# A change to a kernel

A Trainium2 kernel in Tile. Each change is traced through the code before it is run; then its result is given, and at the end why.

## The inputs

From the reference program:

~~~python
D_MODEL = 2048
BATCH = 1
SEQ = 256
DEPTH = 2
DEC_BATCH = 8
DEC_SEQ = 8
PAST_LEN = 2048
PAGE_SIZE = 128
N_MIXERS = 2
N_CONV_LAYERS = (DEPTH + 1) // 2
N_ATTN_LAYERS = DEPTH // 2
CONV_WIDTH = 31
CONV_STATE = CONV_WIDTH - 1
WINDOWS = (128, 512, 2048)
DILATIONS = (1, 4, 16)
N_GROUPS = 3
HEAD_DIM = 128
HEADS_PER_GROUP = D_MODEL // (2 * HEAD_DIM)
GROUP_WIDTH = HEADS_PER_GROUP * HEAD_DIM
QKV_WIDTH = N_GROUPS * 3 * GROUP_WIDTH
D_FF = 4 * D_MODEL
RMS_EPS = 1e-6
LN_EPS = 1e-5
NEG_INF = -1e30
SCALE = HEAD_DIM ** -0.5
kernel_name = "conformer_conv_dilated_swa_hybrid_step"
_first_inputs = setup_inputs
_narrow_inputs = setup_inputs
~~~

The reference program's inputs, by name, type and shape:

~~~text
x_prompt: float32 [1, 256, 2048]
x_sample: float32 [8, 8, 2048]
state_conv: float32 [1, 8, 30, 2048]
cache_kv_w128: float32 [1, 8, 128, 2, 8, 128]
cache_kv_w512: float32 [1, 8, 512, 2, 8, 128]
cache_kv_w2048: float32 [1, 8, 2048, 2, 8, 128]
norm_mix: float32 [2, 2048]
norm_mlp: float32 [2, 2048]
norm_final: float32 [2048]
conv_w_pw1: float32 [1, 2048, 4096]
conv_b_pw1: float32 [1, 4096]
conv_w_dw: float32 [1, 31, 2048]
conv_b_dw: float32 [1, 2048]
conv_ln_g: float32 [1, 2048]
conv_ln_b: float32 [1, 2048]
conv_w_pw2: float32 [1, 2048, 2048]
conv_b_pw2: float32 [1, 2048]
attn_w_qkv: float32 [1, 2048, 9216]
attn_w_o: float32 [1, 1024, 2048]
mlp_w1: float32 [2, 2048, 8192]
mlp_w2: float32 [2, 8192, 2048]
~~~

## The kernel

This version passes the check below. Parts that the changes do not touch are left out, as marked.

~~~python
from contextlib import ExitStack
import concourse.bass as bass
import concourse.tile as tile
from concourse import mybir
from concourse._compat import with_exitstack
import concourse._compat as _compat
def _warn_once_fixed(msg, *args, **kwargs):
    kwargs.pop("level", None)
    pass
_compat.warn_once_per_call_stack = _warn_once_fixed
_compat.log.warn_once_per_call_stack = _warn_once_fixed
try:
    import concourse.bass as _b
    _b.log.warn_once_per_call_stack = _warn_once_fixed
except Exception:
    pass
F32 = mybir.dt.float32
F32R = mybir.dt.float32r
BF = mybir.dt.bfloat16
AF = mybir.ActivationFunctionType
OP = mybir.AluOpType
AX = mybir.AxisListType
D = 2048
KB = D // 128
SEQ = 256
NB = 8
NS = 8
T = SEQ + NB * NS
H = 8
G = 3
CW = 31
HALO = CW - 1
SEG = HALO + 8
NSEG = T // 8
RMS_EPS = 1e-6
LN_EPS = 1e-5
NEG = -1e30
SCALE = 128 ** -0.5
WINDOWS = (128, 512, 2048)
DILATIONS = (1, 4, 16)
NKEY = 1664
NNEW = 192
HA = 6
V_MIX = (0, 16)
V_MLP = (32, 48)
V_FIN = 64
V_BPW1 = 80
V_BDW = 112
V_LNG = 128
V_LNB = 144
V_BPW2 = 160
V_N = 176
C_ID = 0
C_I2 = 128
C_SEL = 192
C_MN = 200
C_N = C_MN + NNEW
B_ID = 0
B_MS = 128
B_MP = B_MS + NKEY
B_N = B_MP + 1152
CV_TAPS = {14: (11, 12), 15: (12, 12)}
@with_exitstack
def decoder_step(ctx: ExitStack, tc: tile.TileContext, I, O):
    nc = tc.nc
    pe, act, dve, pool, sp = nc.tensor, nc.scalar, nc.vector, nc.gpsimd, nc.sync
    consts = ctx.enter_context(tc.tile_pool(name="consts", bufs=1))
    rings = ctx.enter_context(tc.tile_pool(name="rings", bufs=3))
    small = ctx.enter_context(tc.tile_pool(name="small", bufs=2))
    big = ctx.enter_context(tc.tile_pool(name="big", bufs=1))
    tmps = [tc.tile_pool(name="tmp", bufs=2)]
    tmp = tmps[0].__enter__()
    psum = ctx.enter_context(tc.tile_pool(name="psum", bufs=3, space=bass.MemoryType.PSUM))
    x = consts.tile([128, KB, T], F32, name="x")
    vecs = consts.tile([128, V_N], F32, name="vecs")
    act.dma_start(vecs[:, :V_BPW1], I["vecs"][:, :V_BPW1])
    ones = consts.tile([128, 128], F32, name="ones")
    pool.memset(ones, 1.0)
    cst = consts.tile([128, C_N], F32, name="cst")
    ident = cst[:, C_ID:C_ID + 128]
    i2 = cst[:, C_I2:C_I2 + 64]
    sel = cst[:, C_SEL:C_SEL + 8]
    def vec(o):
        return vecs[:, o:o + 1]
    def mm_tile():
        return psum.tile([128, 512], F32, name="mm", bufs=3)
    def s_tile():
        return psum.tile([128, 512], F32, name="s", bufs=3)
    def o_tile():
        return psum.tile([128, 1024], F32, name="o", bufs=1)
    def load(src, units=16):
        raw = rings.tile([128, 2048], F32, name="raw", bufs=4)
        sp.dma_start(raw[:, :units * 128], src)
        return raw
    def split(raw, u0, units):
        n = units * 128
        wh = rings.tile([128, 1024], F32R, name="wh", bufs=4)
        wl = rings.tile([128, 1024], F32R, name="wl", bufs=4)
        r = raw[:, u0 * 128:u0 * 128 + n]
        act.activation(wh[:, :n], r, AF.Copy)
        dve.tensor_sub(wl[:, :n], r, wh[:, :n])
        return wh, wl
    class Chunk:
        def __init__(self, src, units=16):
            self.raw, self.units, self.parts = load(src, units), units, {}
        def part(self, p):
            if p not in self.parts:
                self.parts[p] = split(self.raw, 8 * p, min(8, self.units - 8 * p))
            return self.parts[p]
        def __getitem__(self, u):
            wh, wl = self.part(u // 8)
            c = (u % 8) * 128
            return wh[:, c:c + 128], wl[:, c:c + 128]
    def mm3(ps, w, xh, xl, start, stop):
        wh, wl = w
        pe.matmul(ps, wh, xh, start=start, stop=False)
        pe.matmul(ps, wh, xl, start=False, stop=False)
        pe.matmul(ps, wl, xh, start=False, stop=stop)
    def split_in(hi, lo, src, scale=None):
        if scale is None:
            act.activation(hi, src, AF.Copy)
            dve.tensor_sub(lo, src, hi)
        else:
            act.activation(hi, src, AF.Copy, scale=scale)
            dve.scalar_tensor_tensor(lo, src, scale, hi, op0=OP.mult, op1=OP.subtract)
    tiny = consts.tile([128, 2], F32, name="tiny")
    def rsqrt(out, v, after=None, temps=None):
        if after is not None:
            act.activation(tiny[:, 0:1], after, AF.Sqrt)
        s, y = temps or (tmp.tile([128, T], F32, name="q", bufs=2) for _ in range(2))
        act.activation(s, v, AF.Sqrt)
        if after is not None:
            act.activation(tiny[:, 1:2], s[:, :1], AF.Sigmoid)
        dve.reciprocal(y, s)
        dve.tensor_mul(s, y, y)
        dve.scalar_tensor_tensor(s, s, -0.5, v, op0=OP.mult, op1=OP.mult)
        dve.scalar_tensor_tensor(out, s, 1.5, y, op0=OP.add, op1=OP.mult)
    def tokens(acc, n, eps):
        ps = s_tile()
        rs = small.tile([128, 4, 4], F32, name="rs", bufs=1)
        v, y, u, w = (rs[:, i, :3] for i in range(4))
        dve.memset(rs, 1.0)
        for i in range(3):
            m = min(128, T - 128 * i)
            pe.matmul(ps[:m, i:i + 1], acc[:, 128 * i:128 * i + m], ones[:, :1], start=True, stop=True)
        dve.tensor_scalar(rs[:, 0, :2], ps[:, :2], 1.0 / n, eps, op0=OP.mult, op1=OP.add)
        dve.tensor_scalar(rs[:64, 0, 2:3], ps[:64, 2:3], 1.0 / n, eps, op0=OP.mult, op1=OP.add)
        act.activation(u, v, AF.Sqrt)
        dve.reciprocal(y, u)
        dve.tensor_mul(u, y, y)
        dve.scalar_tensor_tensor(w, u, -0.5, v, op0=OP.mult, op1=OP.mult)
        dve.scalar_tensor_tensor(u, w, 1.5, y, op0=OP.add, op1=OP.mult)
        dg = tmp.tile([128, T], F32, name="q", bufs=2)
        for i in range(3):
            m = min(128, T - 128 * i)
            dve.tensor_scalar(dg[:m, 128 * i:128 * i + m], ident[:m, :m], u[:m, i:i + 1], None, op0=OP.mult)
        pr = s_tile()
        for i in range(3):
            m = min(128, T - 128 * i)
            pe.matmul(pr[:, 128 * i:128 * i + m], ones[:m], dg[:m, 128 * i:128 * i + m], start=True, stop=True)
        return pr[:, :T]
    class Norm:
        def __init__(self, gain):
            self.gain = gain
            self.acc = small.tile([128, T], F32, name="acc", bufs=1)
            self.n = 0
        def add(self, kb, sq=None):
            if self.n == 0:
                act.activation(self.acc, x[:, kb], AF.Square)
            else:
                if sq is None:
                    sq = tmp.tile([128, T], F32, name="sq", bufs=2)
                act.activation(sq, x[:, kb], AF.Square)
                dve.tensor_add(self.acc, self.acc, sq)
            self.n += 1
        def split(self, kb, hi, lo):
            split_in(hi[:, kb], lo[:, kb], x[:, kb], vec(self.gain + kb))
        def finish(self, temps=None):
            ps = s_tile()
            pe.matmul(ps[:, :T], ones, self.acc, start=True, stop=True)
            v, *rest = temps or [tmp.tile([128, T], F32, name="sg", bufs=2)]
            dve.tensor_scalar(v, ps[:, :T], 1.0 / D, RMS_EPS, op0=OP.mult, op1=OP.add)
            self.r = small.tile([128, T], F32, name="r", bufs=1)
            rsqrt(self.r, v, temps=rest)
    def weave(a, b):
        i = j = 0
        while i < len(a) or j < len(b):
            if j * len(a) <= i * len(b) and j < len(b) or i == len(a):
                b[j]()
                j += 1
            else:
                a[i]()
                i += 1
    if True:
        xh = big.tile([128, KB, T], F32R, name="bh")
        xl = big.tile([128, KB, T], F32R, name="bl")
        ah = big.tile([128, KB, T], F32R, name="ah")
        al = big.tile([128, KB, T], F32R, name="al")
        norm = Norm(V_MIX[0])
        act.activation(tiny[:, 0:1], ones[:, 0:1], AF.Sqrt)
        w0 = {}
        for q in range(8):
            if q == 2:
                w0[1] = Chunk(I["pw1"][1])
            if q == 6:
                w0[0] = Chunk(I["pw1"][0])
            sp.dma_start(x[:, 2 * q:2 * q + 2, :], I["xT"][:, 2 * q:2 * q + 2, :])
            for kb in (2 * q, 2 * q + 1):
                norm.split(kb, xh, xl)
                norm.add(kb)
        sp.dma_start(cst, I["cst"])
        sp.dma_start(vecs[:, V_BPW1:], I["vecs"][:, V_BPW1:])
        ps0 = {j: mm_tile()[:, :T] for j in (1, 0)}
        for j in (1, 0):
            for kt in range(KB):
                mm3(ps0[j], w0[j][kt], xh[:, kt], xl[:, kt], kt == 0, kt == KB - 1)
        pr = tokens(norm.acc, D, RMS_EPS)
        with tc.tile_pool(name="conv", bufs=1) as conv:
            w1 = {j: Chunk(I["pw1"][2 + j]) for j in (1, 0)}
            wdw = conv.tile([128, KB * CW], F32, name="wdw")
            sp.dma_start(wdw, I["wdw"])
            sts = {}
            def state(f):
                q = f // 4
                if q not in sts:
                    sts[q] = conv.tile([128, 4, NB * HALO], F32, name="st", bufs=2)
                    sp.dma_start(sts[q], I["st"][:, 4 * q:4 * q + 4])
                return sts[q][:, f % 4].rearrange("p (b r) -> p b r", b=NB)
            state(0)
            r0 = small.tile([128, T], F32, name="r", bufs=1)
            act.activation(r0, pr, AF.Copy)
            for kb in range(KB):
                t = conv.tile([128, T], F32, name="pacc", bufs=4)
# ... lines 234 to 236 left out
            d = big.tile([128, KB, T], F32, name="bh")
            stats = o_tile()
            gates = []
            negm = conv.tile([128, T], F32, name="negm")
            wbuf = big.tile([128, 3, NSEG, SEG], F32, name="bl")
            def glu_steps(f):
                box = {}
                def half(j, k):
                    def go():
                        if f == 0:
                            if k == 0:
                                box[j] = conv.tile([128, T], F32, name="pacc", bufs=4)
                                dve.tensor_mul(box[j], ps0[j], r0)
                            return
                        if f == 1 and k == 0:
                            box["w"] = w1[j]
                            box[j] = mm_tile()[:, :T]
                        elif k == 0:
                            box["w"] = Chunk(I["pw1"][2 * f + j])
                            box[j] = mm_tile()[:, :T]
                        for kt in range(8 * k, 8 * k + 8):
                            mm3(box[j], box["w"][kt], ah[:, kt], al[:, kt], kt == 0, kt == KB - 1)
                    return go
                def gate():
                    box["s"] = sg = tmp.tile([128, T], F32, name="sg", bufs=2)
                    gates.append(sg)
                    act.activation(sg, box[1], AF.Sigmoid, bias=vec(V_BPW1 + KB + f))
                def rest():
                    gl = conv.tile([128, HALO + T], F32, name="gl", bufs=2)
# ... lines 266 to 280 left out
            def dw(f, k):
                return wdw[:, f * CW + k:f * CW + k + 1]
            def seg(a):
                return a.rearrange("p (a b) -> p a b", b=8)
            def tap_steps(fs):
# ... lines 286 to 288 left out
                def win(f, k):
                    return wbuf[:, f % 3, :, k:k + 8]
                def begin():
                    for f in fs:
                        box[f] = s_tile()
                        box["p", f] = pa = conv.tile([128, T], F32, name="pacc", bufs=4)
                        act.activation(seg(pa), win(f, k_pool), AF.Identity, scale=dw(f, k_pool), bias=vec(V_BDW + f))
                        if n_pe:
                            box["pe"] = pt_ = mm_tile()
                            for i in range(n_pe):
                                dg = conv.tile([128, 128], F32, name="dg", bufs=8)
                                act.activation(dg, ident, AF.Copy, scale=dw(f, n_dve + i))
                                pe.matmul(seg(pt_[:, :T]), dg, win(f, n_dve + i), start=(i == 0), stop=(i == n_pe - 1))
                def pool_taps(i):
                    n = CW - k_pool - 1
                    for k in range(k_pool + 1 + n * i // n_dve, k_pool + 1 + n * (i + 1) // n_dve):
                        for f in fs:
                            pa = box["p", f]
                            pr_ = conv.tile([128, T], F32, name="prod", bufs=4)
                            act.activation(seg(pr_), win(f, k), AF.Copy, scale=dw(f, k))
                            pool.tensor_add(pa, pa, pr_)
                def tap(k):
                    def go():
                        pool_taps(k)
                        for f in fs:
                            a = seg(box[f][:, :T])
                            if k:
                                dve.scalar_tensor_tensor(a, win(f, k), dw(f, k), a, op0=OP.mult, op1=OP.add)
                            elif f < 2:
                                dve.tensor_scalar(a, win(f, k), dw(f, k), None, op0=OP.mult)
                            else:
                                dve.scalar_tensor_tensor(a, win(f, k), dw(f, k), seg(negm), op0=OP.mult, op1=OP.add)
                    return go
                def end():
                    for f in fs:
                        dve.tensor_add(d[:, f], box[f][:, :T], box["p", f])
                        if n_pe:
                            dve.tensor_add(d[:, f], box["pe"][:, :T], d[:, f])
                        if f == 0:
                            ps = s_tile()
                            pe.matmul(ps[:, :T], ones, d[:, 0], start=True, stop=True)
                            act.activation(negm, ps[:, :T], AF.Copy, scale=-1.0 / 128)
                        if f < 2:
                            dve.tensor_add(d[:, f], d[:, f], negm)
                        sq = tmp.tile([128, T], F32, name="sq", bufs=2)
                        act.activation(sq, d[:, f], AF.Square)
                        pe.matmul(stats[:, :T], ones, d[:, f], start=(f == 0), stop=(f == KB - 1))
                        pe.matmul(stats[:, 512:512 + T], ones, sq, start=(f == 0), stop=(f == KB - 1))
                return [begin] + [tap(k) for k in range(n_dve)] + [end]
            units = [[f, f + 1] for f in range(0, KB, 2)]
            prev = []
            for fs in units + [None]:
                main = [g for f in fs for g in glu_steps(f)] if fs else []
                weave(main, prev)
                prev = (tap_steps(fs) if fs[0] < KB - 2 else tap_steps(fs[:1]) + tap_steps(fs[1:])) if fs else []
        e1 = small.tile([128, T], F32, name="acc", bufs=1)
        v = tmp.tile([128, T], F32, name="sg", bufs=2)
        t = tmp.tile([128, T], F32, name="sq", bufs=2)
        act.activation(e1, stats[:, :T], AF.Copy, scale=1.0 / D)
        dve.tensor_scalar(v, stats[:, 512:512 + T], 1.0 / D, LN_EPS, op0=OP.mult, op1=OP.add)
        dve.tensor_mul(t, e1, e1)
        dve.tensor_sub(v, v, t)
        rstd = small.tile([128, T], F32, name="r", bufs=1)
        rsqrt(rstd, v, gates[-1][:, :1])
        dve.tensor_mul(e1, e1, rstd)
        for kb in range(KB):
            t = tmp.tile([128, T], F32, name="sq", bufs=2)
            sg = tmp.tile([128, T], F32, name="sg", bufs=2)
            dve.tensor_mul(d[:, kb], d[:, kb], rstd)
            pool.tensor_sub(d[:, kb], d[:, kb], e1)
            act.activation(sg, d[:, kb], AF.Sigmoid, scale=vec(V_LNG + kb), bias=vec(V_LNB + kb))
            act.activation(t, d[:, kb], AF.Identity, scale=vec(V_LNG + kb), bias=vec(V_LNB + kb))
            dve.tensor_mul(t, t, sg)
            split_in(ah[:, kb], al[:, kb], t)
        bh = big.tile([128, KB, T], F32R, name="bh")
        bl = big.tile([128, KB, T], F32R, name="bl")
        norm = Norm(V_MLP[0])
        def pw2_out(ob, ps):
            dve.scalar_tensor_tensor(x[:, ob], ps, vec(V_BPW2 + ob), x[:, ob], op0=OP.add, op1=OP.add)
            norm.split(ob, bh, bl)
            norm.add(ob)
        ps4 = [mm_tile()[:, :T] for _ in range(3)] + [s_tile()[:, :T]]
        for q in range(4):
            w = Chunk(I["pw2a"][q])
            for j in range(4):
                kt = 4 * q + j
                for ob in range(4):
                    mm3(ps4[ob], w[4 * j + ob], ah[:, kt], al[:, kt], kt == 0, kt == KB - 1)
        for ob in range(4):
            pw2_out(ob, ps4[ob])
        for ob in range(4, KB):
            w = Chunk(I["pw2b"][ob - 4])
            ps = mm_tile()[:, :T]
            for kt in range(KB):
                mm3(ps, w[kt], ah[:, kt], al[:, kt], kt == 0, kt == KB - 1)
            pw2_out(ob, ps)
    def product(src, hi, lo):
        w = Chunk(src)
        ps = mm_tile()[:, :T]
        for kt in range(KB):
            mm3(ps, w[kt], hi[:, kt], lo[:, kt], kt == 0, kt == KB - 1)
        return ps
    def mlp(layer, norm, done):
        hh = big.tile([128, KB, T], F32R, name="ah")
        hl = big.tile([128, KB, T], F32R, name="al")
        for hc in range(4):
            for ob in range(KB):
                ps = product(I[f"w1_{layer}"][hc * KB + ob], bh, bl)
                if hc == 0 and ob == 0:
                    norm.finish()
                t = tmp.tile([128, T], F32, name="sg", bufs=2)
                q = tmp.tile([128, T], F32, name="q", bufs=2)
                dve.scalar_tensor_tensor(t, ps, 0.0, norm.r, op0=OP.max, op1=OP.mult)
                act.activation(q, t, AF.Square)
                split_in(hh[:, ob], hl[:, ob], q)
            for ob in range(KB):
                ps = product(I[f"w2_{layer}"][hc, ob], hh, hl)
                dve.tensor_add(x[:, ob], x[:, ob], ps)
                if hc == 3:
                    done(ob)
    nxt = Norm(V_MIX[1])
    def done0(ob):
        nxt.split(ob, bh, bl)
        nxt.add(ob)
    mlp(0, norm, done0)
    norm = nxt
    tmps[0].__exit__(None, None, None)
    tmp = None
    with tc.tile_pool(name="attn", bufs=1) as ap:
        oo = big.tile([128, 2, H, T], F32R, name="ah")
        oh, ol = oo[:, 0], oo[:, 1]
        zz = big.tile([128, 3 * 1024 + 13 * 128], F32R, name="al")
        qpad = zz[:, :3072].rearrange("p (g b c) -> p g b c", g=3, b=NB)
        pt = zz[:, 3072:].rearrange("p (t c) -> p t c", t=13)
        dve.tensor_scalar(zz[:, :3072].rearrange("p (a b) -> p a b", b=128),
                          ones[:, None, :].to_broadcast([128, 24, 128]), 0.0, None, op0=OP.mult)
        cb = ap.tile([128, B_N], BF, name="cb")
        pool.dma_start(cb, I["cb"])
        idb = cb[:, B_ID:B_ID + 128]
        B = {}
        def diag(g, c):
            z = zz[:, g * 1024 + c:g * 1024 + c + 1]
            return bass.AP(tensor=z.tensor, offset=z.offset, ap=[list(z.ap[0]), [136, 8], [1, 8]])
        class Stream:
            AHEAD = 3
            def __init__(self):
                self.todo, self.later = [], []
            def add(self, pe_, post=None, chunk=None, part=0):
                self.todo.append((pe_, post, chunk, part))
            def run(self):
                halves = []
                for _, _, c, p in self.todo:
                    if c is not None and (c, p) not in halves:
                        halves.append((c, p))
                order = []
                for c, _ in halves:
                    if c not in order:
                        order.append(c)
                nload = nsplit = 0
                def loads(upto):
                    nonlocal nload
                    while nload < min(upto, len(order)):
                        order[nload].load()
                        nload += 1
                for pe_, post, c, p in self.todo:
                    need = halves.index((c, p)) if c is not None else nsplit - 1 - self.AHEAD
                    while nsplit < min(need + 1 + self.AHEAD, len(halves)):
                        k, q = halves[nsplit]
                        loads(order.index(k) + 1)
                        k.part(q)
                        loads(order.index(k) + (3 if q == k.parts_n - 1 else 2))
                        nsplit += 1
                    if pe_ is not None:
                        pe_()
                    last, self.later = self.later, ([post] if post is not None else [])
                    for f in last:
                        f()
                for f in self.later:
                    f()
        class Late:
            def __init__(self, src, units=16):
                self.src, self.units, self.parts, self.raw = src, units, {}, None
                self.parts_n = -(-units // 8)
            def load(self):
                self.raw = load(self.src, self.units)
            def part(self, p):
                if p not in self.parts:
                    self.parts[p] = split(self.raw, 8 * p, min(8, self.units - 8 * p))
                return self.parts[p]
            def __getitem__(self, u):
                wh, wl = self.part(u // 8)
                c = (u % 8) * 128
                return wh[:, c:c + 128], wl[:, c:c + 128]
        def softmax_tail(S, m, rows):
            l = small.tile([128, 1], F32, name="l")
            act.activation(S, S, AF.Exp, bias=m[:rows], accum_out=l[:rows])
            dve.reciprocal(l[:rows], l[:rows])
            dve.tensor_scalar(S, S, l[:rows], None, op0=OP.mult)
        def side(h):
            E = {}
            L = []
            def step(w, pe_, post=None, chunk=None, part=0):
                L.append((w, (pe_, post, chunk, part)))
            def v_t(g):
                def go():
                    if g == 0:
                        E["vn"] = ap.tile([128, 3, 3, 128], F32, name="vn")
                    v = B[h, 2, g]
                    E["vt", g] = ps = s_tile()
                    for kb in range(2):
                        pe.transpose(ps[:, kb * 128:kb * 128 + 128], v[:, kb * 128:kb * 128 + 128], ident)
                    pe.transpose(ps[:64, 256:384], v[:, SEQ:], ident)
                def post():
                    ps, vn = E["vt", g], E["vn"]
                    act.activation(vn[:, g, 0:2], ps[:, :256].rearrange("p (a b) -> p a b", a=2), AF.Copy)
                    act.activation(vn[:64, g, 2], ps[:64, 256:384], AF.Copy)
                step(.3, go, post)
            def q_fill():
                for g in range(G):
                    q = B[h, 0, g][:, SEQ:].rearrange("p (b s) -> p b s", b=NB)
                    act.activation(diag(g, 0), q, AF.Copy)
                    dve.tensor_sub(diag(g, 64), q, diag(g, 0))
            def new_s():
                def go():
                    E["new"] = ps = s_tile()
                    for g in range(G):
                        pe.matmul(ps[:64, g * 64:g * 64 + 64], B[h, 0, g][:, SEQ:], B[h, 1, g][:, SEQ:], start=True,
                                  stop=True)
                def post():
                    E["S"] = S = ap.tile([64, NKEY + NNEW], F32, name="S")
                    E["m"] = small.tile([64, 8], F32, name="m")
                    dve.tensor_add(S[:, NKEY:], E["new"][:64, :NNEW], cst[:64, C_MN:C_MN + NNEW])
                    dve.tensor_reduce(E["m"][:, 0:1], S[:, NKEY:], axis=AX.X, op=OP.max)
                step(.3, go, post)
            def p_s(i):
                n = 128 * (i + 1)
                off = B_MP + (0 if i == 0 else 384)
                gss = ((0, 1, 2),) if i == 0 else ((0, 1), (2,))
                def go():
                    if i == 1:
                        both = o_tile()
                    for gs in gss:
                        E["ps", i, gs] = ps = s_tile() if i == 0 else both[:, 512 * (gs[0] // 2):512 * (gs[0] // 2) + 512]
                        for a, g in enumerate(gs):
                            pe.matmul(ps[:, a * n:a * n + n], B[h, 0, g][:, i * 128:i * 128 + 128], B[h, 1, g][:, :n],
                                      start=True, stop=True)
                def post():
                    if i == 0:
                        sp_ = ap.tile([128, 1536], F32, name="Sp")
                        E["Sp"], E["ptp"] = sp_[:, :768], sp_[:, 768:].rearrange("p (a b) -> p a b", b=128)
                    S = E["Sp"]
                    done = 0
                    for gs in gss:
                        w = len(gs) * n
                        dve.tensor_add(S[:, done:done + w], E["ps", i, gs][:, :w], cb[:, off + done:off + done + w])
                        done += w
                    m = small.tile([128, 1], F32, name="mx")
                    dve.tensor_reduce(m, S[:, :3 * n], axis=AX.X, op=OP.max, negate=True)
                    softmax_tail(S[:, :3 * n], m, 128)
                step(.3, go, post)
            def p_t(i, c0):
                def go():
                    E["pt", i, c0] = ps = s_tile()
                    for c in range(3):
                        pe.transpose(ps[:, c * 128:c * 128 + 128], E["Sp"][:, (c0 + c) * 128:(c0 + c + 1) * 128], ident)
                def post():
                    act.activation(E["ptp"][:, c0:c0 + 3], E["pt", i, c0][:, :384].rearrange("p (a b) -> p a b", a=3), AF.Copy)
                step(.3, go, post)
            def p_o(i):
                n = i + 1
                def go():
                    E["po"] = ps = s_tile()
                    for c in range(3 * n):
                        g, kb = divmod(c, n)
                        pe.matmul(ps[:, :128], E["vn"][:, g, kb], E["ptp"][:, c], start=(c == 0), stop=(c == 3 * n - 1))
                def post():
                    cs = slice(i * 128, i * 128 + 128)
                    split_in(oh[:, h, cs], ol[:, h, cs], E["po"][:, :128])
                step(.3, go, post)
            C0 = {0: (0, 512), 2: (512, 128), 3: (640, 512), 5: (1152, 512)}
            def qk(k):
# ... lines 570 to 574 left out
                def half(p):
                    b0 = 0 if k == 2 else (0 if first else 4) + 2 * p
                    done = last and (k == 2 or p == 1)
                    def go():
                        if first and p == 0:
                            E["qk"] = ps = s_tile()
                            pe.matmul(ps[:, :n], idb, cb[:, B_MS + c0:B_MS + c0 + n], start=True, stop=False)
                        ps = E["qk"]
                        wh, wl = c.part(p)
                        for j in range(nb):
                            pe.matmul(ps[:, :n], qpad[:, g, b0 + j], wh[:, j * n:j * n + n], start=False, stop=False)
                            pe.matmul(ps[:, :n], qpad[:, g, b0 + j], wl[:, j * n:j * n + n], start=False,
                                      stop=(done and j == nb - 1))
                        if done:
                            E["out", k] = ps
                    def post():
                        ps, S = E["out", k], E["S"]
                        act.activation(S[:, c0:c0 + n], ps[:64, :n], AF.Copy)
                        dve.tensor_add(S[:, c0:c0 + n], ps[64:128, :n], S[:, c0:c0 + n])
                        dve.tensor_reduce(E["m"][:, k:k + 1], S[:, c0:c0 + n], axis=AX.X, op=OP.max)
# ... lines 595 to 597 left out
            def s_soft():
                m = E["m"]
                n = small.tile([64, 1], F32, name="mn")
                dve.tensor_max(m[:, 3:4], m[:, 0:1], m[:, 1:2])
                dve.tensor_max(m[:, 5:6], m[:, 2:3], m[:, 4:5])
                dve.tensor_max(m[:, 7:8], m[:, 6:7], m[:, 3:4])
                dve.tensor_max(m[:, 0:1], m[:, 7:8], m[:, 5:6])
                dve.tensor_scalar(n, m[:, 0:1], -1.0, None, op0=OP.mult)
                softmax_tail(E["S"], n, 64)
            def s_t(t0, n):
                def go():
                    E["st", t0] = ps = s_tile()
                    for t in range(n):
                        c = (t0 + t) * 128
                        pe.transpose(ps[:, t * 64:t * 64 + 64], E["S"][:, c:c + 128], ident[:64, :64])
                def post():
                    pv = E["st", t0][:, :n * 64].rearrange("p (t c) -> p t c", t=n)
                    act.activation(pt[:, t0:t0 + n, 0:64], pv, AF.Copy)
                    dve.tensor_sub(pt[:, t0:t0 + n, 64:128], pv, pt[:, t0:t0 + n, 0:64])
                step(.3, go, post)
            def n_t():
                def go():
                    E["nt"] = ps = s_tile()
                    for g in range(G):
                        c = NKEY + g * 64
                        pe.transpose(ps[:64, g * 64:g * 64 + 64], E["S"][:, c:c + 64], ident[:64, :64])
                def post():
                    E["pn"] = pn = ap.tile([64, NNEW], F32, name="pn")
                    act.activation(pn, E["nt"][:64, :NNEW], AF.Copy)
                step(.3, go, post)
            def pv(t):
                if t % 2 == 0:
                    E["v", t // 2] = Late(I["v"][h, t // 2]) if t < 12 else Late(I["v6"][h], 8)
                c = E["v", t // 2]
                def go():
                    if t == 0:
                        E["o"] = o_tile()
                    for wi, w in enumerate(c.part(t % 2)):
                        for a in range(2):
                            pe.matmul(E["o"][:, a * 512:a * 512 + 512], pt[:, t], w[:, a * 512:a * 512 + 512],
                                      start=(t == 0 and wi == 0), stop=(t == 12 and wi == 1))
                step(1.25, go, None, c, t % 2)
            def s_red():
                om = ap.tile([128, NB, 128], F32, name="Sp")
                E["orr"] = ap.tile([128, 128], F32, name="orr")
                dve.tensor_tensor(om, E["o"].rearrange("p (b d) -> p b d", b=NB),
                                  sel[:, :, None].to_broadcast([128, NB, 128]), op=OP.mult)
                dve.tensor_reduce(E["orr"], om.rearrange("p b d -> p d b"), axis=AX.X, op=OP.add)
            def s_out():
                def go():
                    E["so"] = ps = s_tile()
                    pe.matmul(ps[:, :64], E["orr"], i2, start=True, stop=False)
                    for g in range(G):
                        pe.matmul(ps[:, :64], E["vn"][:64, g, 2], E["pn"][:, g * 64:g * 64 + 64], start=False,
                                  stop=(g == G - 1))
                def post():
                    split_in(oh[:, h, SEQ:], ol[:, h, SEQ:], E["so"][:, :64])
                step(.3, go, post)
            for g in range(G):
                v_t(g)
            step(0, None, q_fill)
            new_s()
            p_s(0)
# ... lines 661 to 675 left out
            p_o(1)
            qk(5)
            qk(6)
            step(2, None, None)
            step(1, None, s_soft)
            step(5, None, None)
            s_t(0, 8)
            s_t(8, 5)
            n_t()
            for t in range(13):
                pv(t)
            step(.5, None, None)
            step(1.5, None, s_red)
            s_out()
            return L
        def qkv_steps(h):
            L = []
            for j in range(9):
                c = Late(I["qkv"][h, j])
                box = {}
                def quarter(q, c=c, j=j, box=box):
                    def go():
                        if q == 0:
                            box["ps"] = mm_tile()[:, :T]
                        for kt in range(4 * q, 4 * q + 4):
                            mm3(box["ps"], c[kt], bh[:, kt], bl[:, kt], kt == 0, kt == KB - 1)
                    def post():
                        r, g = 2 - j // 3, j % 3
                        ps = box["ps"]
                        if h == 0 and j == 0:
                            w3 = ap.tile([128, 3, T], F32, name="Sp")
                            norm.finish([w3[:, i] for i in range(3)])
                        t = ap.tile([128, T], F32, name=f"{'qkv'[r]}{g}")
                        if r == 0:
                            dve.scalar_tensor_tensor(t, ps, SCALE, norm.r, op0=OP.mult, op1=OP.mult)
                        else:
                            dve.tensor_mul(t, ps, norm.r)
                            pool.dma_start(O["kv"][h, r - 1, g], t)
                        B[h, r, g] = t
                    L.append((go, post if q == 3 else None, c, q // 2))
                for q in range(4):
                    quarter(q)
            return L
        def wo_steps():
            L = []
            for j in range(8):
                c = Late(I["woa"][j], 2 * HA)
                for a in range(2):
                    for q in range(2):
                        def go(j=j, a=a, c=c, q=q, box={}):
                            if q == 0:
                                B["wo", j, a] = mm_tile()[:, :T]
                            for k in range(3 * q, 3 * q + 3):
                                mm3(B["wo", j, a], c[a * HA + k], oh[:, k], ol[:, k], k == 0, k == HA - 1)
                        def post(j=j, a=a):
                            ob = 2 * j + a
                            dve.tensor_add(x[:, ob], x[:, ob], B["wo", j, a])
                        L.append((go, post if q else None, c, (a * HA + 3 * q + 2) // 8))
            return L
        def merge(main, L):
            S = Stream()
            total = sum(w for w, _ in L) or 1
            i, done = 0, 0.0
            for w, st_ in L:
                S.add(*st_)
                done += w
                while i < len(main) and i < done / total * len(main):
                    S.add(*main[i])
                    i += 1
            for m in main[i:]:
                S.add(*m)
            S.run()
        with tc.manual_schedule():
            for h in range(H):
                merge(qkv_steps(h), side(h - 1) if h else [])
            merge(wo_steps(), side(H - 1))
        norm = Norm(V_MLP[1])
        for q in range(2):
            w = Chunk(I["wob"][q])
            for a in range(8):
                ob = 8 * q + a
                ps = mm_tile()[:, :T]
                for k in range(2):
                    mm3(ps, w[2 * a + k], oh[:, HA + k], ol[:, HA + k], k == 0, k == 1)
                dve.tensor_add(x[:, ob], x[:, ob], ps)
                norm.split(ob, bh, bl)
                norm.add(ob, ap.tile([128, T], F32, name=f"q{ob % 3}"))
    nxt = Norm(V_FIN)
    tmp = ctx.enter_context(tc.tile_pool(name="tmp2", bufs=2))
    fin = []
    def done1(ob):
        if ob == 0:
            fin.append(big.tile([128, KB, T], F32, name="bh"))
        xg = fin[0]
        nxt.add(ob)
        act.activation(xg[:, ob], x[:, ob], AF.Copy, scale=vec(V_FIN + ob))
    mlp(1, norm, done1)
    pr = tokens(nxt.acc, D, RMS_EPS)
    xg = fin[0]
    r1 = small.tile([128, T], F32, name="r", bufs=1)
    act.activation(r1, pr, AF.Copy)
    for q in range(4):
        s4 = slice(4 * q, 4 * q + 4)
        (pool if q == 3 else dve).tensor_tensor(xg[:, s4], xg[:, s4], r1[:, None, :].to_broadcast([128, 4, T]), op=OP.mult)
    for q in range(4):
        s4 = slice(4 * q, 4 * q + 4)
        sp.dma_start(O["y"][:, s4], xg[:, s4])
def _masks():
    import numpy as np
    import ml_dtypes
    cst = np.zeros((128, C_N), np.float32)
    cst[:, C_ID:C_ID + 128] = np.eye(128)
    cst[:, C_I2:C_I2 + 64] = np.concatenate([np.eye(64), np.eye(64)])
    for p in range(128):
        cst[p, C_SEL + p % 64 // 8] = 1.0
    mn = np.full((64, G, 64), NEG, np.float32)
    ms = np.full((128, NKEY), NEG, np.float32)
    ms[64:] = 0
    mp = np.full((2, 128, G, 256), NEG, np.float32)
    for b in range(NB):
        for s in range(NS):
            p = 8 * b + s
            for g in range(G):
                for s2 in range(s + 1):
                    if (s - s2) % DILATIONS[g] == 0:
                        mn[p, g, 8 * b + s2] = 0
            ms[p, np.arange(s, 512) if False else [r for r in range(512) if r % 4 == s % 4 and r >= s]] = 0
            ms[p, [512 + r for r in range(128) if r >= s]] = 0
            ms[p, 640 + 128 * s:768 + 128 * s] = 0
    for q in range(256):
        for g in range(G):
            for k in range(q + 1):
                if (q - k) % DILATIONS[g] == 0 and q - k <= WINDOWS[g]:
                    mp[q // 128, q % 128, g, k] = 0
    cst[:64, C_MN:] = mn.reshape(64, NNEW)
    cb = np.zeros((128, B_N), np.float32)
    cb[:64, B_ID:B_ID + 64] = np.eye(64)
    cb[:, B_MS:B_MS + NKEY] = ms
    cb[:, B_MP:B_MP + 384] = mp[0][:, :, :128].reshape(128, 384)
    cb[:, B_MP + 384:] = mp[1].reshape(128, 768)
    return cst, cb.astype(ml_dtypes.bfloat16)
def _layout(i):
    import numpy as np
    c = np.ascontiguousarray
    def cols(v):
        return v.reshape(-1, 128).T
    def tiles(w):
        k, n = w.shape
        return w.reshape(k // 128, 128, n // 128, 128).transpose(2, 1, 0, 3)
    a = {}
    xs = np.concatenate([i["x_prompt"].reshape(SEQ, D), i["x_sample"].reshape(NB * NS, D)])
# ... lines 827 to 831 left out
         cols(i["conv_ln_b"][0]), cols(i["conv_b_pw2"][0])], axis=1))
    a["wdw"] = c(wdw)
    a["st"] = c(i["state_conv"][0].reshape(NB, HALO, KB, 128).transpose(3, 2, 0, 1).reshape(128, KB, NB * HALO))
    pw1 = tiles(i["conv_w_pw1"][0])
    a["pw1"] = c(pw1.reshape(2, KB, 128, KB, 128).transpose(1, 0, 2, 3, 4).reshape(2 * KB, 128, 2048))
    pw2 = tiles(i["conv_w_pw2"][0])
    a["pw2a"] = c(pw2[:4].reshape(4, 128, 4, 4, 128).transpose(2, 1, 3, 0, 4).reshape(4, 128, 2048))
    a["pw2b"] = c(pw2[4:].reshape(12, 128, 2048))
    for n in range(2):
        a[f"w1_{n}"] = c(tiles(i["mlp_w1"][n]).reshape(64, 128, 2048))
        a[f"w2_{n}"] = c(i["mlp_w2"][n].reshape(4, KB, 128, KB, 128).transpose(0, 3, 2, 1, 4).reshape(4, KB, 128, 2048))
    w = i["attn_w_qkv"][0].reshape(KB, 128, G, 3, H, 128)[:, :, :, ::-1]
    a["qkv"] = c(w.transpose(4, 3, 2, 1, 0, 5).reshape(H, 9, 128, 2048))
    w = i["attn_w_o"][0].reshape(H, 128, KB, 128)
    a["woa"] = c(w[:HA].reshape(HA, 128, 8, 2, 128).transpose(2, 1, 3, 0, 4).reshape(8, 128, 2 * HA * 128))
    a["wob"] = c(w[HA:].reshape(2, 128, 2, 8, 128).transpose(2, 1, 3, 0, 4).reshape(2, 128, 2048))
    k0 = i["cache_kv_w128"][0][:, :, 0]
    a["k0"] = c(k0.transpose(2, 3, 0, 1).reshape(H, 128, 1024))
    k1 = i["cache_kv_w512"][0][:, :, 0].reshape(2, 4, 512, H, 128)
    a["k1"] = c(k1.transpose(3, 0, 4, 1, 2).reshape(H, 2, 128, 2048))
    c2 = i["cache_kv_w2048"][0].reshape(NB, 128, 16, 2, H, 128)[:, :, :NS]
    k2 = c2[:, :, :, 0].reshape(2, 4, 128, 2, 4, H, 128)
    a["k2"] = c(k2.transpose(5, 3, 0, 6, 1, 4, 2).reshape(H, 4, 128, 2048))
    v1 = i["cache_kv_w512"][0][:, :, 1].reshape(NB, 4, 128, H, 128).transpose(3, 1, 2, 0, 4)
    v0 = i["cache_kv_w128"][0][:, :, 1].reshape(NB, 1, 128, H, 128).transpose(3, 1, 2, 0, 4)
# ... lines 857 to 860 left out
    a["cst"], a["cb"] = _masks()
    return a
_OUT = {"y": (128, KB, T), "cp": (128, KB, HALO), "cs": (128, KB, NB * HALO), "kv": (H, 2, G, 128, T)}
def kernel(**inputs):
# ... lines 865 to 869 left out
    I = {k: nc.dram_tensor(k, v.shape, mybir.dt.from_np(v.dtype), kind="ExternalInput").ap() for k, v in arrays.items()}
    O = {k: nc.dram_tensor("out_" + k, s, F32, kind="ExternalOutput").ap() for k, s in _OUT.items()}
# ... lines 872 to 880 left out
    for g in range(G):
        keep = min(WINDOWS[g], SEQ)
        out.append(c(kv[g, SEQ - keep:SEQ].reshape(1, 1, keep, 2, H, 128)))
        out.append(c(kv[g, SEQ:].reshape(1, NB, NS, 2, H, 128)))
    return tuple(out)
~~~

## The check

Each version is built for the chip and then run in the instruction-level simulator with its race detector on. The run must end, and the outputs must be finite and agree with the reference within bounds. A version can fail by a data race, a semaphore race, a deadlock, NaN or inf, wrong values, a read of memory that it has not written, or a refusal by the build. The simulator fills memory that was never written with NaN and refuses most reads of bytes that still belong to an earlier tile. Tile gives a tile its slot at its first write; tiles of one tag take their slots in the order in which the code first writes them, while other ready work may be reordered; a deadlock over slots is found when the kernel is built.

## Change 1, to the kernel above

~~~diff
--- before.py
+++ after.py
@@ -40,7 +40,7 @@
 DILATIONS = (1, 4, 16)
 NKEY = 1664
 NNEW = 192
-HA = 6
+HA = 7
 V_MIX = (0, 16)
 V_MLP = (32, 48)
 V_FIN = 64
@@ -164,14 +164,14 @@
             self.gain = gain
             self.acc = small.tile([128, T], F32, name="acc", bufs=1)
             self.n = 0
-        def add(self, kb, sq=None):
+        def add(self, kb, sq=None, eng=dve):
             if self.n == 0:
                 act.activation(self.acc, x[:, kb], AF.Square)
             else:
                 if sq is None:
                     sq = tmp.tile([128, T], F32, name="sq", bufs=2)
                 act.activation(sq, x[:, kb], AF.Square)
-                dve.tensor_add(self.acc, self.acc, sq)
+                eng.tensor_add(self.acc, self.acc, sq)
             self.n += 1
         def split(self, kb, hi, lo):
             split_in(hi[:, kb], lo[:, kb], x[:, kb], vec(self.gain + kb))
@@ -351,11 +351,23 @@
         rstd = small.tile([128, T], F32, name="r", bufs=1)
         rsqrt(rstd, v, gates[-1][:, :1])
         dve.tensor_mul(e1, e1, rstd)
+        tb = big.tile([128, KB, T], F32, name="bl")
+        ps4 = [mm_tile()[:, :T] for _ in range(3)] + [s_tile()[:, :T]]
+        def pw2a(q):
+            if q < 0:
+                return
+            w = Chunk(I["pw2a"][q])
+            for j in range(4):
+                kt = 4 * q + j
+                for ob in range(4):
+                    mm3(ps4[ob], w[4 * j + ob], ah[:, kt], al[:, kt], kt == 0, kt == KB - 1)
         for kb in range(KB):
-            t = tmp.tile([128, T], F32, name="sq", bufs=2)
-            sg = tmp.tile([128, T], F32, name="sg", bufs=2)
+            if kb % 4 == 0:
+                pw2a(kb // 4 - 1)
+            t = tb[:, kb]
+            sg = tmp.tile([128, T], F32, name=("sg", "q", "sq")[kb % 3], bufs=2)
             dve.tensor_mul(d[:, kb], d[:, kb], rstd)
-            pool.tensor_sub(d[:, kb], d[:, kb], e1)
+            (dve if kb < 2 else pool).tensor_sub(d[:, kb], d[:, kb], e1)
             act.activation(sg, d[:, kb], AF.Sigmoid, scale=vec(V_LNG + kb), bias=vec(V_LNB + kb))
             act.activation(t, d[:, kb], AF.Identity, scale=vec(V_LNG + kb), bias=vec(V_LNB + kb))
             dve.tensor_mul(t, t, sg)
@@ -367,13 +379,7 @@
             dve.scalar_tensor_tensor(x[:, ob], ps, vec(V_BPW2 + ob), x[:, ob], op0=OP.add, op1=OP.add)
             norm.split(ob, bh, bl)
             norm.add(ob)
-        ps4 = [mm_tile()[:, :T] for _ in range(3)] + [s_tile()[:, :T]]
-        for q in range(4):
-            w = Chunk(I["pw2a"][q])
-            for j in range(4):
-                kt = 4 * q + j
-                for ob in range(4):
-                    mm3(ps4[ob], w[4 * j + ob], ah[:, kt], al[:, kt], kt == 0, kt == KB - 1)
+        pw2a(3)
         for ob in range(4):
             pw2_out(ob, ps4[ob])
         for ob in range(4, KB):
@@ -388,12 +394,26 @@
         for kt in range(KB):
             mm3(ps, w[kt], hi[:, kt], lo[:, kt], kt == 0, kt == KB - 1)
         return ps
+    def four(src, ps4, hi, lo):
+        for q in range(4):
+            w = Chunk(src[q])
+            for j in range(4):
+                kt = 4 * q + j
+                for ob in range(4):
+                    mm3(ps4[ob], w[4 * j + ob], hi[:, kt], lo[:, kt], kt == 0, kt == KB - 1)
     def mlp(layer, norm, done):
         hh = big.tile([128, KB, T], F32R, name="ah")
         hl = big.tile([128, KB, T], F32R, name="al")
         for hc in range(4):
+            ps4 = []
             for ob in range(KB):
-                ps = product(I[f"w1_{layer}"][hc * KB + ob], bh, bl)
+                if layer == 1 and hc == 0 and ob < 4:
+                    if ob == 0:
+                        ps4 = [mm_tile()[:, :T] for _ in range(3)] + [s_tile()[:, :T]]
+                        four(I["w1a_1"], ps4, bh, bl)
+                    ps = ps4[ob]
+                else:
+                    ps = product(I[f"w1_{layer}"][hc * KB + ob], bh, bl)
                 if hc == 0 and ob == 0:
                     norm.finish()
                 t = tmp.tile([128, T], F32, name="sg", bufs=2)
@@ -456,7 +476,7 @@
                         k, q = halves[nsplit]
                         loads(order.index(k) + 1)
                         k.part(q)
-                        loads(order.index(k) + (3 if q == k.parts_n - 1 else 2))
+                        loads(order.index(k) + (5 if q == k.parts_n - 1 else 4))
                         nsplit += 1
                     if pe_ is not None:
                         pe_()
@@ -682,10 +702,11 @@
             s_t(0, 8)
             s_t(8, 5)
             n_t()
+            step(1.5, None, None)
             for t in range(13):
                 pv(t)
             step(.5, None, None)
-            step(1.5, None, s_red)
+            step(1.5 if h < H - 1 else 4.5, None, s_red)
             s_out()
             return L
         def qkv_steps(h):
@@ -722,18 +743,17 @@
                 c = Late(I["woa"][j], 2 * HA)
                 for a in range(2):
                     for q in range(2):
-                        def go(j=j, a=a, c=c, q=q, box={}):
+                        def go(j=j, a=a, c=c, q=q):
                             if q == 0:
                                 B["wo", j, a] = mm_tile()[:, :T]
-                            for k in range(3 * q, 3 * q + 3):
+                            for k in range(4 * q, min(4 * q + 4, HA)):
                                 mm3(B["wo", j, a], c[a * HA + k], oh[:, k], ol[:, k], k == 0, k == HA - 1)
                         def post(j=j, a=a):
                             ob = 2 * j + a
                             dve.tensor_add(x[:, ob], x[:, ob], B["wo", j, a])
-                        L.append((go, post if q else None, c, (a * HA + 3 * q + 2) // 8))
+                        L.append((go, post if q else None, c, (a * HA + (6 if q else 3)) // 8))
             return L
         def merge(main, L):
-            S = Stream()
             total = sum(w for w, _ in L) or 1
             i, done = 0, 0.0
             for w, st_ in L:
@@ -744,22 +764,29 @@
                     i += 1
             for m in main[i:]:
                 S.add(*m)
-            S.run()
+        norm2 = Norm(V_MLP[1])
+        def wob_steps():
+            L = []
+            c = Late(I["wob"])
+            for ob in range(KB):
+                def go(ob=ob):
+                    B["wob", ob] = ps = mm_tile()[:, :T]
+                    mm3(ps, c[ob], oh[:, HA], ol[:, HA], True, True)
+                def post(ob=ob):
+                    dve.tensor_add(x[:, ob], x[:, ob], B["wob", ob])
+                    norm2.split(ob, bh, bl)
+                    norm2.add(ob, ap.tile([128, T], F32, name=f"q{ob % 3}"), pool)
+                L.append((go, post, c, ob // 8))
+            return L
         with tc.manual_schedule():
+            S = Stream()
             for h in range(H):
                 merge(qkv_steps(h), side(h - 1) if h else [])
             merge(wo_steps(), side(H - 1))
-        norm = Norm(V_MLP[1])
-        for q in range(2):
-            w = Chunk(I["wob"][q])
-            for a in range(8):
-                ob = 8 * q + a
-                ps = mm_tile()[:, :T]
-                for k in range(2):
-                    mm3(ps, w[2 * a + k], oh[:, HA + k], ol[:, HA + k], k == 0, k == 1)
-                dve.tensor_add(x[:, ob], x[:, ob], ps)
-                norm.split(ob, bh, bl)
-                norm.add(ob, ap.tile([128, T], F32, name=f"q{ob % 3}"))
+            for st_ in wob_steps():
+                S.add(*st_)
+            S.run()
+        norm = norm2
     nxt = Norm(V_FIN)
     tmp = ctx.enter_context(tc.tile_pool(name="tmp2", bufs=2))
     fin = []
@@ -774,12 +801,11 @@
     xg = fin[0]
     r1 = small.tile([128, T], F32, name="r", bufs=1)
     act.activation(r1, pr, AF.Copy)
-    for q in range(4):
-        s4 = slice(4 * q, 4 * q + 4)
-        (pool if q == 3 else dve).tensor_tensor(xg[:, s4], xg[:, s4], r1[:, None, :].to_broadcast([128, 4, T]), op=OP.mult)
-    for q in range(4):
-        s4 = slice(4 * q, 4 * q + 4)
-        sp.dma_start(O["y"][:, s4], xg[:, s4])
+    for q in range(8):
+        s2 = slice(2 * q, 2 * q + 2)
+        (pool if q in (3, 6) else dve).tensor_tensor(xg[:, s2], xg[:, s2], r1[:, None, :].to_broadcast([128, 2, T]),
+                                                     op=OP.mult)
+        (act if q % 2 else sp).dma_start(O["y"][:, s2], xg[:, s2])
 def _masks():
     import numpy as np
     import ml_dtypes
@@ -838,13 +864,16 @@
     a["pw2a"] = c(pw2[:4].reshape(4, 128, 4, 4, 128).transpose(2, 1, 3, 0, 4).reshape(4, 128, 2048))
     a["pw2b"] = c(pw2[4:].reshape(12, 128, 2048))
     for n in range(2):
-        a[f"w1_{n}"] = c(tiles(i["mlp_w1"][n]).reshape(64, 128, 2048))
+        w1 = tiles(i["mlp_w1"][n])
+        a[f"w1_{n}"] = c(w1.reshape(64, 128, 2048))
+        if n == 1:
+            a["w1a_1"] = c(w1[:4].reshape(4, 128, 4, 4, 128).transpose(2, 1, 3, 0, 4).reshape(4, 128, 2048))
         a[f"w2_{n}"] = c(i["mlp_w2"][n].reshape(4, KB, 128, KB, 128).transpose(0, 3, 2, 1, 4).reshape(4, KB, 128, 2048))
     w = i["attn_w_qkv"][0].reshape(KB, 128, G, 3, H, 128)[:, :, :, ::-1]
     a["qkv"] = c(w.transpose(4, 3, 2, 1, 0, 5).reshape(H, 9, 128, 2048))
     w = i["attn_w_o"][0].reshape(H, 128, KB, 128)
     a["woa"] = c(w[:HA].reshape(HA, 128, 8, 2, 128).transpose(2, 1, 3, 0, 4).reshape(8, 128, 2 * HA * 128))
-    a["wob"] = c(w[HA:].reshape(2, 128, 2, 8, 128).transpose(2, 1, 3, 0, 4).reshape(2, 128, 2048))
+    a["wob"] = c(w[HA].reshape(128, 2048))
     k0 = i["cache_kv_w128"][0][:, :, 0]
     a["k0"] = c(k0.transpose(2, 3, 0, 1).reshape(H, 128, 1024))
     k1 = i["cache_kv_w512"][0][:, :, 0].reshape(2, 4, 512, H, 128)
~~~

### Trace

1. The hunks, in order.
 - `HA = 7`: shapes of `woa` and `wob`, and the heads read by the wo and wob steps.
 - `Norm.add` gains `eng=dve`: engine of the `acc` add.
 - Conv tail: `tb` on tag "bl", `ps4` (three "mm" and one "s") moved before the LN loop, `pw2a(q)` inside it, `sg` rotating over tags "sg", "q", "sq", `tensor_sub` on dve for kb 0 and 1.
 - `four` and `w1a_1`: the first four outputs of mlp layer 1.
 - `Stream.run`: raw loads reach 4 or 5 chunks ahead instead of 2 or 3.
 - `side`: an extra 1.5 step before pv; the `s_red` weight is 4.5 for the last head.
 - `wo_steps`: k split 4+3. `merge`: no own Stream and no run.
 - `wob_steps` joins the same Stream, with `norm2`; one `S.run()` at the end.
 - Output: eight slices, DMAs alternating sp and act. `_layout`: `w1a_1` and `wob`.

2. LN loop. `pw2a(-1)` returns at kb=0. At kb=4 `pw2a(0)` reads `ah[:, 0:4]`, written at kb 0..3; at kb=8 and kb=12 it reads 4..7 and 8..11; `pw2a(3)` after the loop reads 12..15. `start` is at kt=0 and `stop` at kt=15, four separate banks. No other PSUM tile is first written between them. Closed.

3. `tb` on "bl": 16*320*4 = 20480 B, the size of `xl`, so no growth. The slot passes from `wbuf` (last read by the taps) to `tb` at kb=0, and to `bl` in `pw2_out`, after all `split_in` reads of `t`. `acc` passes from `e1` to `norm.acc`, whose first write is in `pw2_out`, after the last `tensor_sub` with `e1`. The "q" and "sq" tags hold [128, T] F32 tiles as well. Closed.

4. `four`. `tiles(w1)` is (64, 128, 16, 128). `w1[:4]` reshapes to (ob, p, q, j, n) and transposes to (q, p, j, ob, n), so unit 4*j+ob is right. `ps4` takes 3 mm and 1 s banks, and `norm.finish()` takes another s bank of three. At ob=4 `product` takes the mm slot whose read at ob=0 stands earlier in the code. Closed.

5. Loads ahead, raw has 4 slots. After the first part of chunk k is split, loads reach k+3: four chunks. After the last part they reach k+4, with k fully read: four again. Where halves of two chunks interleave, a load can wait for a later split of an older chunk; that wait sits on the sp queue, and of that queue the older split needs only a load issued before it. Closed.

6. wo indices, 14 units, parts of 8 and 6. a=0: units 0..3 and 4..6, declared parts 3//8=0 and 6//8=0. a=1: q=0 reads units 7..10 with declared part 10//8=1; unit 7 lies in part 0. Can the fourth half ahead have taken part 0's slot? The split of half i+4 is emitted before this read of half i, so ACT waits for PE. PE needs the two halves of its chunk, already issued, and an mm slot whose reader `post` was issued several steps earlier. No cycle. Declared parts appear in the order 0, 1. `wob`: ob 0..7 part 0, 8..15 part 1, and `w[HA]` has unit ob at columns 128*ob. Closed.

7. One run over everything: which names are bound late? Posts read `norm.r`, and `norm = norm2` stands after `S.run()`, so they see the old norm. `norm2.acc` is first written in a wob post, after `norm.finish` read the old `acc`. The pool add touches SBUF only. Tags q0..q2 of `ap` are last read by head 7's score steps, before any wob step. Closed.

8. Posts are delayed by one step, and earlier each merge's run flushed them with `for f in self.later: f()`. Now only the end of everything flushes. At a head boundary, does something need the post of the last step? Which step is last in a merge needs the weights. The L total has left-out terms, but the printed ones alone give above 30: 13*1.25 = 16.25, plus 2+1+5, plus the 1.5 steps and the .3 steps.

9. Tail of a merge for qkv (36 mains). After `s_red` only `s_out` (.3) remains, so `done / total * len(main)` is 36 - 10.8/total, above 35. Hence i reaches 36 before `s_out` is added, and `s_out` is the last entry. The next head's `v_t(0)` go runs before `s_out`'s post; it reads `B[h, 2, 0]`, set long before. That post then writes `oh[:, h-1, SEQ:]`. Harmless here.

10. Does wo read head 6 in time? Order: s_out(6) go, v_t(0) go of head 7, post of s_out(6), then wo step 0 (k 0..3), then wo step 1 (k 4..6). Head 6 is written before its read. Closed.

11. Tail of the last merge (32 mains, `s_red` weight 4.5). After `s_red` the bound is 32 - 9.6/total, above 31 for total above 30, so all 32 wo steps are in before `s_out(7)`. `s_out(7)` is the last entry, and `for st_ in wob_steps(): S.add(*st_)` puts wob step 0 directly after it.

12. Running those two entries by hand.
 - Entry s_out(7): `pe_()` writes `E["so"]`; then `last, self.later = self.later, [post]`. The post with `split_in(oh[:, h, SEQ:], ol[:, h, SEQ:], E["so"][:, :64])` is held.
 - Entry wob 0: `pe_()` runs `mm3(ps, c[ob], oh[:, HA], ol[:, HA], True, True)`, which reads `oh[:, 7, 0:320]` and the same of `ol`. Only afterwards does `for f in last: f()` emit the held `split_in`.
 
 Does anything else write `oh[:, 7, 256:320]` earlier? `p_o` writes columns 0..255 only, and `oo` has no memset. So the matmuls of ob=0 read 64 columns of `oo` which this tile has never had written. Tracked dependencies follow code order, so they make the write wait for the read, not the reverse. The slot "ah" last held `hh` of mlp layer 0, so those bytes still belong to an earlier tile.

13. Does an intervening entry save it? That would need a wo step after `s_out`, ruled out in step 11. The extra weight 4.5 delays only `s_red`, giving a few wo steps between `s_red` and `s_out`, none after. ob 1..15 do come after the write, so only ob=0 is hit. The old code flushed at the end of `merge` before the wob products.

14. Output tail: each slice of 2 blocks is multiplied and then sent; dve, pool, sp and act are all legal on SBUF. The DMA from act is HWDGE, no cast. Closed.

15. Weighing. The one fault is wob step 0 reading head 7's sample columns of `oh` and `ol` one step before their `split_in` is issued. It holds on every schedule, as it is in the code order itself. The values would also be wrong for ob=0, but the read of another tile's bytes is met first. The forecast is a refused read of unwritten or stale bytes.

Verdict before the run: it reads memory that it has not written, or goes out of bounds (chance of passing: 4 in 100).

### Result

The version read memory that it had not written, or went out of bounds.

~~~text
RuntimeError: Attempt to read data for sbuf tensor ah_12619 (id: 1386) accessed memory that's potentially conflicting with
  - ah_4523 (line 405, id: 597)
~~~

## Trying a fix

Step 12 found this fault. `ah_12619` is `oo`, read by wob step 0 before the held `split_in` of `s_out(7)`; `ah_4523`, line 405, is layer 0's `hh`. An empty entry before the wob steps flushes that post.

~~~diff
--- before.py
+++ after.py
@@ -784,4 +784,5 @@
                 merge(qkv_steps(h), side(h - 1) if h else [])
             merge(wo_steps(), side(H - 1))
+            S.add(None)
             for st_ in wob_steps():
                 S.add(*st_)
~~~

The empty entry has no chunk, so it starts no split; it runs the held `post`, and wob step 0 then reads written columns of `oh` and `ol`. The post needs only the `s_out` matmuls issued before it, so no cycle and no space are added. The remaining risk is a fault in the wob steps, the pool add or `four` that the first refusal hid; none shows in the printed code. Chance of passing: 88 in 100.

The patched version passed the check.

The run confirms that the order of the last `s_out` post and wob step 0 was what failed; outputs now agree within bounds in the simulator, and the patched version was not run on a chip. It cures the fault: `S.add(None)` emits the held post and starts no split or load. It gives up no part of the change and no legal overlap, since wob step 0 needs those columns. An empty entry after `s_out()` in `side` should do by the code (not run).

## Why change 1 failed

The deciding rule, from `Stream.run` in the code, is that a post is issued after the next entry's `pe_`, and dependencies follow that order. Before the change each merge had its own Stream, and its run flushed the last post ahead of the wob products. A chip would multiply old `hh` data into block 0 of `x` for the 64 sample tokens: wrong values.

The trace in hindsight. Step 12 decided it, resting on step 11, which recounts correctly: 32 - 9.6/total exceeds 31, since the printed weights with 4.5 sum to 33.75 before any left-out term. Step 1 is false in "raw loads reach 4 or 5 chunks ahead instead of 2 or 3": those are the offsets passed to `loads`; the reach is 3 or 4 chunks ahead instead of 1 or 2, as step 5 then has it. Step 13 is false in "delays only `s_red`": `merge` adds main entries after the step whose weight it has just counted, so the weight 4.5 puts more wo steps between `s_red` and `s_out` and does not hold back `s_red`. Its conclusion that no wo step follows `s_out` stands. The first run confirms that the stale read is met before any value comparison. The weights behind step 8 are partly left out, but the printed ones suffice for its bound. The patched version keeps the load depth, the `wo_steps` part order and the single run, and passed with them; no run tested any of these alone.

To carry over. When separate software-pipelined runs are merged into one stream that defers each post past the next entry's matmuls, check at each former run boundary whether the next entry reads what the held post writes, or overwrites what it still has to read.
